# A change to a kernel

A Trainium2 kernel in raw Bass. Each change is traced through the code before it is run; then its result is given, and at the end why.

## The inputs

From the reference program:

~~~python
D_MODEL = 1024
BATCH = 1
SEQ = 1024
DEPTH = 1
D_MIX = D_MODEL
RET_HEADS = 4
RET_QK_DIM = 64
RET_V_DIM = 128
RET_QK = RET_HEADS * RET_QK_DIM
RET_WIDTH = RET_HEADS * RET_V_DIM
GDN_HEADS = 4
GDN_HEAD_DIM = 128
GDN_WIDTH = GDN_HEADS * GDN_HEAD_DIM
CONV_K = 4
CONV_CH = 3 * GDN_WIDTH
CHUNK = 128
ROPE_BASE = 10000.0
NORM_EPS = 1e-6
PEER_HEADS = 8
PEER_KEYS = 128
PEER_EXPERTS = PEER_KEYS * PEER_KEYS
PEER_QDIM = 256
PEER_HALF = PEER_QDIM // 2
PEER_TOPK = 16
PEER_BLOCK = 128
SPLITS = (RET_QK, RET_QK, RET_WIDTH, RET_WIDTH, GDN_WIDTH, GDN_WIDTH, GDN_WIDTH, GDN_WIDTH, GDN_HEADS, GDN_HEADS)
IN_COLS = sum(SPLITS)
kernel_name = 'hybrid_retention_gdn_peer'
_drawn_inputs = setup_inputs
def setup_inputs(seed: int = 0) -> dict:
    key = jax.random.key(seed)
    ks = jax.random.split(key, 16)
    f32 = jnp.float32
    def nrm(k, shape, scale):
        return jax.random.normal(k, shape, f32) * scale
    x = nrm(ks[0], (BATCH, SEQ, D_MODEL), 1.0)
    ln1_w = 1.0 + nrm(ks[1], (DEPTH, D_MODEL), 0.02)
    w_in = nrm(ks[2], (DEPTH, D_MODEL, IN_COLS), D_MODEL ** -0.5)
    ret_norm_w = 1.0 + nrm(ks[3], (DEPTH, RET_WIDTH), 0.02)
    conv_w = nrm(ks[4], (DEPTH, CONV_K, CONV_CH), CONV_K ** -0.5)
    A_log = jnp.log(jax.random.uniform(ks[5], (DEPTH, GDN_HEADS), f32, 1.0, 16.0))
    dt = jnp.exp(jax.random.uniform(ks[6], (DEPTH, GDN_HEADS), f32, np.log(1e-3), np.log(1e-1)))
    dt_bias = dt + jnp.log(-jnp.expm1(-dt))
    gdn_norm_w = 1.0 + nrm(ks[7], (DEPTH, GDN_HEAD_DIM), 0.02)
    w_out = nrm(ks[8], (DEPTH, D_MIX, D_MODEL), D_MIX ** -0.5)
    ln2_w = 1.0 + nrm(ks[9], (DEPTH, D_MODEL), 0.02)
    peer_wq = nrm(ks[10], (DEPTH, D_MODEL, PEER_HEADS * PEER_QDIM), D_MODEL ** -0.5)
    peer_keys = nrm(ks[11], (DEPTH, PEER_HEADS, 2, PEER_KEYS, PEER_HALF), PEER_HALF ** -0.5)
    peer_u = nrm(ks[12], (DEPTH, PEER_EXPERTS, D_MODEL), D_MODEL ** -0.5)
    peer_v = nrm(ks[13], (DEPTH, PEER_EXPERTS, D_MODEL), PEER_HEADS ** -0.5)
    lnf_w = 1.0 + nrm(ks[14], (D_MODEL,), 0.02)
    return {'x': x, 'ln1_w': ln1_w, 'w_in': w_in, 'ret_norm_w': ret_norm_w, 'conv_w': conv_w,
            'A_log': A_log, 'dt_bias': dt_bias, 'gdn_norm_w': gdn_norm_w, 'w_out': w_out,
            'ln2_w': ln2_w, 'peer_wq': peer_wq, 'peer_keys': peer_keys, 'peer_u': peer_u,
            'peer_v': peer_v, 'lnf_w': lnf_w}
def setup_inputs(seed=0):
    import zlib
    import numpy as np
    out = dict(_drawn_inputs(seed))
    spreads = {}
    factors = {'ret_norm_w': 43.566, 'gdn_norm_w': 40.732, 'lnf_w': 23.71, 'ln2_w': 17.854}
    for name, (base, spread) in spreads.items():
        noise = np.random.default_rng([zlib.crc32(name.encode()), seed]).standard_normal(out[name].shape)
        drawn = base * np.exp(spread * noise) if base else spread * noise
        out[name] = __import__('jax').numpy.asarray(drawn.astype(out[name].dtype))
    for name, factor in factors.items():
        out[name] = (out[name] * factor).astype(out[name].dtype)
    return out
~~~

## The kernel

This version passes the check below. Parts that the changes do not touch are left out, as marked.

~~~python
from contextlib import ExitStack
import concourse.bass as bass
import numpy as np
from concourse import mybir
ALU = mybir.AluOpType
ACT = mybir.ActivationFunctionType
AX = mybir.AxisListType.X
F32 = mybir.dt.float32
U32 = mybir.dt.uint32
P = 128
D = 1024
KT = D // P
SEQ = 1024
NCH = SEQ // P
H = 4
DV = 128
EPS = 1e-6
WB = 256
IN_BLOCKS, OUT_BLOCKS, Q_BLOCKS = 14, 4, 8
BLOCKS = IN_BLOCKS + OUT_BLOCKS + Q_BLOCKS
PH, TOPK, KEYS = 8, 16, 128
SLOTS = PH * TOPK
PAIRS = SLOTS // 2
STEPS = NCH * PAIRS
LAG = 1
RING = 10
DIAGS = 6
DOTS = 16
LEVELS = 7
LOWEST = -3.0e38
CANDS = 4 * TOPK + (TOPK - 4) * 4
# ... lines 32 to 38 stand in the diff
IN_NAMES = ("gk", "gq", "gv", "rqk", "rv", "rg", "gz")
LATE_NAMES, LATE_EVENTS = IN_NAMES[3:], ("qk_in", "vr_in", "gR_in", "gG_in")
AHEAD = {"start": (0,), "alone": (0,), "first": (0, 1), "second": ()}
def uses_of(kind):
    def projection(name, event, m=1, i=0):
# ... lines 44 to 50 stand in the diff
        if kind == "start":
            steps = {level + 1: names for level, names in steps.items()}
        made = own((f"P{i}", "inv_P", LEVELS - 1, i - 1)) + steps.get(i, [])
        if i < LEVELS - 1:
            made += own((f"Q{i}", "inv_T", LEVELS - 2, i - 1))
        return made + own((f"R{i}", "inv_TT", LEVELS, i))
    both = int(kind == "start")
    xT = projection("xT0", "hT", 2, both), projection("xT1", "hT", 2, 1)
    uses = [u for pair in zip(*xT) for u in pair]
    for i, name in ((1, "gk"), (0, "gq"), (2, "gv")):
        if i == (0 if kind == "start" else 1):
# ... lines 62 to 75 stand in the diff
    outs, h2T = own(("out0", "x2", 2, 0), ("out1", "x2", 2, 1)), own(("h2T0", "h2T", 2, both), ("h2T1", "h2T", 2, 1))
    rep = own(*[(f"rep{i}", "rep", 4, i) for i in range(4)])
    if kind == "start":
        uses += mT0 + mixed[1:] + mT1 + h2T + own(("q0a", "first_q", 1, 0), ("s0a", "first_s", 1, 0),
                                              ("q0b", "qT", 4, 0), ("s0b", "scores", 4, 0)) + rep
        for i in range(1, 4):
            uses += own((f"q{i}", "qT", 4, i), (f"s{i}", "scores", 4, i))
        return uses
    uses += mixed + mT0 + mT1 + outs + h2T
    for g in range(2):
        uses += own(*[(f"q{i}", "qT", 4, i) for i in (2 * g, 2 * g + 1)])
        uses += own(*[(f"s{i}", "scores", 4, i) for i in (2 * g, 2 * g + 1)])
    return uses + rep
KINDS = ("start", "alone", "first", "second")
USES = {kind: uses_of(kind) for kind in KINDS}
NUSES = {kind: len(USES[kind]) for kind in KINDS}
def started(per, n):
# ... lines 93 to 110 stand in the diff
def loads_of(buffer, k):
# ... lines 112 to 117 stand in the diff
        self.n, self.kind, self.pair = n, KIND[n], KIND[0:n].count("first")
        self.rows_loads = n + 1 - KIND[0:n + 1].count("second")
        self.set = int(self.kind == "second")
        self.ahead = AHEAD[self.kind]
# ... lines 122 to 133 stand in the diff
    return window(n)[1] - window(n)[0]
class Stream:
    def __init__(self, peer_turn, parts=1, known=lambda step: True):
        self.peer_turn, self.parts, self.known, self.done = peer_turn, parts, known, 0
    def __call__(self, place):
        end = min(place - 1e-6, STEPS + LAG)
        while (self.done + 1) / self.parts - 1 < end:
            if not self.known(self.done // self.parts):
                assert self.done // self.parts >= end
                break
            self.peer_turn(*(divmod(self.done, self.parts) if self.parts > 1 else (self.done,)))
            self.done += 1
def chunks(upto, route, mix):
    for n in range(-1, NCH):
        first, last = window(n)
        route(n, lambda f: upto(first + f * (last - first)))
# ... lines 150 to 158 stand in the diff
def build(nc, x, w, w_ab, keysT, uv_tab, cols, rows, head_rows, tables, rope, qdec, small, out):
    with ExitStack() as ctx:
        def sb(name, shape, dt=F32):
            return ctx.enter_context(nc.sbuf_tensor(name, [P, *shape], dt))
        def sem(name):
            return ctx.enter_context(nc.semaphore(name))
        tab = sb("tab", [TAB, P])
        ident, causal, ones = (tab[:, i, :] for i in range(3))
        level_mask = [tab[:, 3 + i, :] for i in range(LEVELS)]
        ret_decay = tab[:, 3 + LEVELS:3 + LEVELS + H, :]
# ... lines 169 to 172 left out
        lnT = sb("lnT", [2, KT])
# ... lines 174 to 180 left out
        w_ab_sb = sb("w_ab_sb", [KT, 2 * H])
        keys_sb = sb("keys_sb", [16, P])
        wbuf = [sb(f"wbuf{i}", [KT, WB]) for i in range(2)]
        acc = [sb(f"acc{i}", [D]) for i in range(2)]
        rowbuf = sb("rowbuf", [D])
        actT = sb("actT", [KT, P])
        actT_ahead = sb("actT_ahead", [KT, P])
        x_ahead = actT_ahead[:, :, :].rearrange("p k t -> p (k t)")
        qk_r = [sb(f"qk_r{i}", [2 * H, 2, 32]) for i in range(2)]
        v_r = [sb(f"v_r{i}", [H, DV]) for i in range(2)]
        gate_r = [sb(f"gate_r{i}", [H, DV]) for i in range(2)]
        gate_g = [sb(f"gate_g{i}", [H, DV]) for i in range(2)]
# ... lines 193 to 213 left out
        NT, attnT, T, TT, Pm, kbe, vb, kbT = (half(i) for i in range(8))
# ... lines 215 to 221 left out
        of_q, of_k, root = slice(64, 68), slice(68, 72), slice(72, 80)
# ... lines 223 to 226 left out
        top_v, top_if, best = piece(0, 16), piece(1, 16), piece(2, PH)
# ... lines 228 to 240 left out
        y_ps = [ctx.enter_context(nc.psum_tensor(f"y_ps{i}", [P, 512], F32)) for i in range(2)]
        per_chunk = {
            "ss1": 1, "sqrt1": 1, "rstd1": 1, "x_norm": 1, "rot": 1, "ret_qd": 1, "ret_out_ready": 1, "sqrt_ret": 1,
            "ret_mixed": 1, "conv_done": 3, "silu_conv": 3, "sq": 1, "beta_k": 1, "sp_in": 1, "exp_ab": 1,
            "ln_ab": 1, "beta_g": 1, "diff": 1, "kk_sums": 1, "exp_diff": 1, "small_exp": 1, "kst_scale": 1, "qd": 1,
            "kbe": 1, "T_init": 1, "gdn_ss": 1, "sqrt_gdn": 1, "mixed": 1, "ss2": 1, "sqrt2": 1, "rstd2": 1,
            "gated": PAIRS, "gelu": PAIRS, "y_sum": 2, "yss": 1, "sqrt_y": 1, "y_out": 1,
# ... lines 248 to 256 stand in the diff
        start_up, other_half = sem("start_up"), sem("other_half")
        w_loaded = [sem(f"w_loaded{i}") for i in range(2)]
        w_free = sem("w_free")
        early_loaded = [sem(f"early_loaded{i}") for i in range(RING)]
        uv_loaded = [sem(f"uv_loaded{i}") for i in range(RING)]
        u_used, v_used, diag_made = sem("u_used"), sem("v_used"), sem("diag_made")
        mix_chain, peer_chain = sem("mix_chain"), sem("peer_chain")
        late_in, rope_loaded = sem("late_in"), sem("rope_loaded")
# ... lines 265 to 275 stand in the diff
                eng.wait_ge(*event_before(name, n))
        def chosen(n, g):
            return sum(len(groups) for groups in GROUPS[0:n]) + g + 1
        def group_of(n, pair):
# ... lines 280 to 291 stand in the diff
                return wbuf[i][:, :, :], w_loaded[i]
            return uv[i][:, :, :].rearrange("p z (k c) -> p (z k) c", c=WB), early_loaded[i]
        block = ctx.enter_context(nc.Block())
        @block.sync
        def _(sp):
            sp.dma_start(rowbuf[:, :], x[0]).then_inc(x_loaded, 16)
            sp.dma_start(ident, tables[:, 0, :]).then_inc(first_in, 16)
            sp.dma_start(lnT[:, :, :], cols[:, 0:2 * KT].rearrange("p (z k) -> p z k", z=2)).then_inc(first_in, 16)
            loads = [0]
            def weights(blocks):
                for b in blocks:
                    k = loads[0]
                    loads[0] += 1
                    if earlier(k) is not None:
                        sp.wait_ge(*consumed(earlier(k)))
                    into, loaded = weight_home(k)
                    sp.dma_start(into, w[b]).then_inc(loaded, 16)
            weights(range(2))
            for dst, src in ((w_ab_sb[:, :, :], w_ab), (headsb[:, :], head_rows.partition_broadcast(P)),
                             (conv_w[:, :, :], cols[:, 2 * KT:2 * KT + 48].rearrange("p (c j) -> p c j", j=4)),
                             (tab[:, 1:, :], tables[:, 1:, :]), (normw[:, :], cols[:, 2 * KT + 48:])):
                sp.dma_start(dst, src).then_inc(const_in, 16)
            for n in range(NCH):
# ... lines 315 to 318 left out
                if c.kind == "first":
                    sp.dma_start(x_ahead, x[n + 1]).then_inc(ahead_loaded, 16)
                if c.kind != "second":
# ... lines 322 to 326 left out
                if n + 1 < NCH and KIND[n + 1] != "second":
# ... lines 328 to 330 left out
        def _(pool):
# ... lines 332 to 349 left out
        def _(pe):
            pe.wait_ge(first_in, 16 * N_FIRST)
            mm, tr = nc.tensor.matmul, nc.tensor.transpose
            def peer_turn(step):
# ... lines 354 to 361 left out
                for z in range(2):
                    for j in range(2):
                        i = 2 * s + j
                        done = mm(y_ps[z][64 * j:64 * j + 64, :], diag[:, i % DIAGS, :],
                                  uv[i % RING][:, 1, 512 * z:512 * z + 512], start=(s % PAIRS == 0),
                                  stop=(s % PAIRS == PAIRS - 1), skip_group_check=True)
                done.then_inc(v_used, 1)
            upto = Stream(peer_turn)
            used, blk = [0], [0]
            def take(n, name):
                u = used[0]
                assert ALL_USES[u][:2] == (n, name), (ALL_USES[u], n, name)
                used[0] += 1
                if u >= BANKS:
                    of, _, taken, _, i, ahead = ALL_USES[u - BANKS]
                    pe.wait_ge(*event(taken, of + ahead, i))
                return bank[u % BANKS]
            def given(ins):
                ins.then_inc(full, 1)
# ... lines 381 to 385 left out
            def weight_block():
                k = blk[0]
                blk[0] += 1
                at_, loaded = weight_home(k)
                pe.wait_ge(loaded, 16 * loads_of(BUFFER[k], k))
                return at_
            def project(n, name, product, sources, between):
                banks = [take(n, name + "+" * a) for a in range(len(sources))]
                for half_ in range(2):
                    wb = weight_block()
                    for b, src in zip(banks, sources):
# ... lines 397 to 399 left out
                        elif src is sources[-1]:
                            last.then_inc(w_free, 1)
# ... lines 402 to 407 left out
            def cols_product(b, half_, wb, src):
                for i in range(2):
                    o = P * (2 * half_ + i)
                    for k in range(KT):
                        last = mm(b[:, o:o + P], wb[:, k, P * i:P * i + P], src[:, k, :],
                                  start=(k == 0), stop=(k == KT - 1))
                return last
            def by_head(n, name, lhs, rhs):
                b = take(n, name)
                for h in range(H):
                    last = mm(b[:, P * h:P * h + P], lhs[:, h, :], rhs[:, h, :], start=True, stop=True)
                given(last)
            def all_rows(n, name, rhs):
                given(mm(take(n, name)[:, :], ones, rhs.rearrange("p h t -> p (h t)"), start=True, stop=True))
            def late_products():
                for i in range(4):
                    if i >= 2:
                        pe.wait_ge(*event(LATE_EVENTS[i - 2], 0))
                    for half_ in range(2):
                        wb = weight_block()
                        for k in range(KT):
                            last = mm(y_ps[i % 2][:, WB * half_:WB * half_ + WB], actT[:, k, :], wb[:, k, :],
                                      start=(k == 0), stop=(k == KT - 1))
                            if k == KT - 1:
                                last.then_inc(late_made if half_ else w_free, 1)
                            yield
                blocks = []
                for i in range(4):
                    if i % 2 == 0:
                        pe.wait_ge(*event(LATE_EVENTS[2 + i // 2], 0))
                    if i == 0:
                        pe.wait_ge(*event("mT", 0, 0))
                    blocks.append(weight_block())
                    for k in range(KT // 2):
                        out_product(blocks, i, k)
                        yield
                pe.wait_ge(*event("mT", 0, 1))
                for i in range(4):
                    for k in range(KT // 2, KT):
                        last = out_product(blocks, i, k)
                        if k == KT - 1:
                            last.then_inc(late_made if i % 2 else w_free, 1)
                        yield
# ... lines 451 to 456 stand in the diff
                for i, t in enumerate(tiles):
                    last = mm(b[:, P * i:P * i + P], qT[:, t, :], keys_sb[:, t, :], start=True, stop=True)
                given(last)
            def sub_scores(n, which):
                for j in which:
                    pe.wait_ge(*event("qT", n, j))
# ... lines 463 to 471 stand in the diff
                    for j in range(2):
                        if n == 0 and j == 1:
                            pe.wait_ge(other_half, 1)
                        transposes(n, f"xT{j}" + "+" * a,
                                   lambda i: rows_in[:, P * (4 * j + i):P * (4 * j + i) + P], 4)
                def gate_product(a, src):
                    b = take(n, "ab" + "+" * a)
# ... lines 479 to 491 stand in the diff
                for name in names:
                    project(n, name, cols_product if name in ("gq", "gk", "gv") else rows_product, projected, between)
                    if n == 0 and name == "gk":
                        pe.wait_ge(const_in, 16 * N_CONST)
                        gate_product(0, actT)
# ... lines 497 to 508 stand in the diff
                given(mm(take(n, "gc")[:, 0:H], causal, st[:, 20:24], start=True, stop=True))
                all_rows(n, "gc_row", T[:, :, :])
                pe.wait_ge(*event("silu_conv", n, 0))
                by_head(n, "kk", conv[:, 4:8, :], conv[:, 4:8, :])
                pe.wait_ge(*event("sq", n))
                b = take(n, "ss")
                for i in range(H):
                    last = mm(b[:, i:i + 1], norms[:, i, :], ones[:, 0:1], start=True, stop=True)
# ... lines 517 to 524 left out
                transposes(n, "vT", lambda i: conv[:, 8 + i, :], 4)
# ... lines 526 to 532 left out
                def ret_scores():
                    pe.wait_ge(*event("ret_qd", n))
                    b = take(n, "ret_s")
                    for h in range(H):
                        last = mm(b[:, P * h:P * h + P], retT[:, 2 + h // 2, :], ret_qz[:, h, :], start=True, stop=True)
                    given(last)
                def ret_out():
                    pe.wait_ge(*event("ret_s", n))
                    pe.wait_ge(*event("vr_in", n))
                    follows(pe, "ret_state", n)
                    b = take(n, "ret_out")
                    for h in range(H):
                        last = mm(b[:, P * h:P * h + P], ret_s[:, h, :], v_r[c.set][:, h, :], start=True, stop=(n == 0))
                        if n > 0:
                            last = mm(b[:, P * h:P * h + P], ret_qd[:, h, :], state_r[:, h // 2, :], start=False, stop=True)
                    given(last)
                    b = take(n, "ret_kv")
# ... lines 550 to 560 left out
                for i in range(1, LEVELS):
                    pe.wait_ge(*(event("inv_TT", n, 0) if i == 1 else event("inv_T", n, i - 2)))
                    if i == LEVELS - 1:
# ... lines 564 to 569 left out
                        pe.wait_ge(*event("inv_TT", n, i - 1))
# ... lines 571 to 582 left out
                    pe.wait_ge(*event("inv_TT", n, i - 1))
# ... lines 584 to 588 left out
                if n == 0:
                    pe.wait_ge(*event("ret_mixed", n))
                    mixed_transposes(0)
                pe.wait_ge(*event("inv_TT", n, LEVELS - 1))
# ... lines 593 to 617 left out
                pe.wait_ge(*event("mixed", n))
# ... lines 619 to 624 left out
                else:
                    pe.wait_ge(*event("ret_mixed", n))
# ... lines 627 to 669 left out
            def route(n, at):
                if n == 0:
                    rest_of_queries(at)
                elif n > 0:
                    steps = iter(range(1, 5))
# ... lines 675 to 686 left out
        def _(act):
            A = nc.scalar.activation
            def peer_turn(step):
                if step < STEPS:
# ... lines 691 to 693 left out
                    for j in range(2):
                        made = A(gated[:, step % 2, j, :], stack, ACT.Copy, scale=gate[n % 2][:, j, pair:pair + 1])
                    made.then_inc(S["gated"], 1)
                    act.wait_ge(u_used, 2 * step + 2)
                    d0 = 2 * step % DOTS
                    A(gelu[:, step % 2, :], dots[:, d0:d0 + 2], ACT.Gelu).then_inc(S["gelu"], 1)
# ... lines 700 to 703 left out
                    for j in range(2):
                        made = A(diag[:, (2 * step + j) % DIAGS, :], gated[:, step % 2, j, :], ACT.Copy,
                                 scale=gelu[:, step % 2, j:j + 1])
                    made.then_inc(diag_made, 1)
                if step % PAIRS == LAG and step > LAG:
                    finish(step // PAIRS - 1)
            def finish(n):
                act.wait_ge(*event("y_sum", n, 1))
                A(h2[n % 2][:, 0, :], acc[n % 2][:, :], ACT.Square, accum_out=st[:, 60:61]).then_inc(S["yss"], 1)
                act.wait_ge(*event("yss", n))
                A(st[:, 59:60], st[:, 60:61], ACT.Sqrt, bias=eps_col[:, 0:1], scale=1.0 / D).then_inc(S["sqrt_y"], 1)
                act.wait_ge(*event("y_out", n))
                act.dma_start(out[n], acc[n % 2][:, :]).then_inc(y_stored, 16)
            upto = Stream(peer_turn)
            def heads(ap):
                return ap[:, :].rearrange("p (h t) -> p h t", t=P)
            def put(name, use, dst, c, f=ACT.Copy, **kw):
                A(dst, heads(filled(act, use, c)), f, **kw).then_inc(S[name], 1)
            def columns(name, use, dst, scale, c):
                b = filled(act, use, c)
                for i in range(4):
                    last = A(dst(i), b[:, P * i:P * i + P], ACT.Copy, scale=scale(i))
                last.then_inc(S[name], 1)
            def inputs(c, at):
                n, ahead = c.n, c.ahead
                at(0.14)
                if n == 0:
                    act.wait_ge(start_up, 3)
                    A(st[:, 84:85], eps_col[:, 0:1], ACT.Sqrt)
                mine = slice(0, D // 2 if n == 0 else D)
                junk = actT[:, :, :].rearrange("p k t -> p (k t)")
                for a in ahead:
# ... lines 736 to 738 left out
                    else:
                        act.wait_ge(x_loaded, 16 * c.rows_loads)
                    A(junk, x_ahead if a else rowbuf[:, :], ACT.Square, accum_out=st[:, 61 * a:61 * a + 1]
                      ).then_inc(S["ss1"], 1)
                for a in ahead:
# ... lines 744 to 750 stand in the diff
                    A(rows_in[:, mine], rows_in[:, mine], ACT.Copy, scale=st[:, 61 * a + 2:61 * a + 3]
# ... lines 752 to 758 stand in the diff
                        columns("hT", f"xT{j}" + "+" * a, lambda i: (actT_ahead if a else actT)[:, 4 * j + i, :],
                                lambda i: lnT[:, 0, 4 * j + i:4 * j + i + 1], c)
                if n == 0:
                    act.wait_ge(const_in, 16 * N_CONST)
                    A(exp_a[:, :], a_log, ACT.Exp).then_inc(start_up, 1)
                def gates_in():
                    for a in ahead:
                        A(ab[a][:, :, :].rearrange("p a h -> p (a h)"), filled(act, "ab" + "+" * a, c)[:, 0:2 * H], ACT.Copy
                          ).then_inc(S["ab_in"], 1)
                at(first + 0.02)
                if n > 0:
                    gates_in()
                done = [0]
                def take_in(name, use, sets, f=ACT.Copy):
# ... lines 773 to 779 stand in the diff
                    take_in(f"conv_in{j}", use, [x_[:, 4 * j:4 * j + 4, 3:P + 3] for x_ in conv_in])
                    if n == 0 and use == "gk":
                        gates_in()
                        softplus(c)
                if c.kind == "start":
                    for dst, src in ((ret_qdec[:, :, :], qdec), (smalls[:, :], small),
                                     (keys_sb[:, :, :], keysT), (lnf_row[:, :], rows.partition_broadcast(P))):
                        act.dma_start(dst, src).then_inc(late_in, 16)
                    return
                follows(act, "ret_qd", n)
# ... lines 790 to 795 stand in the diff
                take_in("gG_in", "gz", [x_[:, :, :] for x_ in gate_g], ACT.Silu)
            def late_in_(i):
                into = (qk_r[0][:, :, :, :].rearrange("p (a h) z d -> p a (h z d)", a=4), v_r[0][:, :, :],
                        gate_r[0][:, :, :], gate_g[0][:, :, :])[i]
                act.wait_ge(late_made, i + 1)
                A(into, heads(y_ps[i % 2]), ACT.Copy if i < 2 else ACT.Silu).then_inc(S[LATE_EVENTS[i]], 1)
            def softplus(c):
                act.wait_ge(*event("ab_in", c.n))
                act.wait_ge(*event("sp_in", c.n))
                A(st[:, 8:12], st[:, 4:8], ACT.Exp)
                A(st[:, 12:16], ab[c.set][:, 1, :], ACT.Exp, scale=-1.0).then_inc(S["exp_ab"], 1)
                act.wait_ge(*event("exp_ab", c.n))
# ... lines 808 to 813 stand in the diff
                def roots():
                    b = filled(act, "ss", c)
                    A(st[:, root][:, 0:H], b[:, 0:H], ACT.Sqrt, bias=eps_col[:, 1:2], scale=float(DV))
                    act.wait_ge(*event("kk_sums", n))
                    A(st[:, root][:, H:2 * H], st[:, 88:92], ACT.Sqrt, bias=eps_col[:, 0:1]).then_inc(S["norm_in"], 1)
                def decays():
                    act.wait_ge(*event("diff", n))
                    A(cmask[:, :, :], cmask[:, :, :], ACT.Exp)
                    A(st[:, 36:44], st[:, 44:52], ACT.Exp).then_inc(S["exp_diff"], 1)
                    put("E", "gc_row", expg[:, :, :], c, ACT.Exp)
# ... lines 824 to 830 left out
                A(norms[:, 0:4, :], conv[:, 0:4, :], ACT.Square).then_inc(S["sq"], 1)
# ... lines 832 to 843 left out
                turn()
                turn()
                if n == 0:
                    late_in_(0)
# ... lines 848 to 858 stand in the diff
                    turn()
                def mixed_in(j):
                    columns("mT", f"mT{j}", lambda i: (actT if n > 0 else actT_ahead)[:, 4 * j + i, :],
                            lambda i: normw[:, H * j + i * (1 - j):H * j + i * (1 - j) + 1], c)
                if n == 0:
                    mixed_in(0)
                if n > 0:
                    put("wT", "wT", wT[:, :, :], c, scale=-1.0)
                if n == 0:
                    late_in_(3)
                turn()
                put("vnew", "vnew", vnew[:, :, :], c)
                if n == 0:
                    A(st[:, 84:85], eps_col[:, 0:1], ACT.Sqrt)
                turn()
                b = filled(act, "gdn_out", c)
                for h in range(H):
                    last = A(qdT[:, h, :], b[:, P * h:P * h + P], ACT.Square, scale=st[:, of_q][:, h:h + 1],
# ... lines 877 to 879 left out
                A(st[:, 32:36], st[:, 52:56], ACT.Sqrt, bias=eps_col[:, 0:1], scale=1.0 / DV).then_inc(S["sqrt_gdn"], 1)
# ... lines 881 to 889 left out
                for j in range(2 if n > 0 else 1):
                    columns("h2T", f"h2T{j}", lambda i: actT[:, 4 * j + i, :],
# ... lines 892 to 894 left out
                A(rowbuf[:, :], acc[n % 2][:, :], ACT.Square, accum_out=st[:, 0:1]).then_inc(S["ss2"], 1)
                act.wait_ge(*event("ss2", n))
                A(st[:, 1:2], st[:, 0:1], ACT.Sqrt, bias=eps_col[:, 0:1], scale=1.0 / D).then_inc(S["sqrt2"], 1)
# ... lines 898 to 902 left out
                if n == 0:
                    two(c, "first_q", "q0a", qT[:, 0:2, :])
# ... lines 905 to 915 left out
            def two(c, name, use, dst, scale=1.0):
                A(dst, heads(filled(act, use, c))[:, 0:2, :], ACT.Copy, scale=scale).then_inc(S[name], 1)
# ... lines 918 to 924 left out
            def gates(n, g):
                act.wait_ge(gate_in, chosen(n, g))
                some = slice(*GROUPS[n][g])
                A(best[:, some, :], best[:, some, :], ACT.Exp).then_inc(gate_exp, 1)
            def route(n, move):
                waiting = [((a + 0.8 * (z - a)) / PH, g) for g, (a, z) in enumerate(GROUPS[n])] if n > 0 else []
                if n == 0:
                    waiting = [(0.22, 1), (0.45, 2), (0.90, 3)]
                def at(f):
                    while waiting and waiting[0][0] <= f:
                        place, g = waiting.pop(0)
                        move(place)
                        gates(n, g)
                    move(f)
# ... lines 939 to 966 left out
        def _(dve):
# ... lines 968 to 1001 left out
            upto = Stream(peer_turn, 2, lambda step: step >= STEPS or step < chosen_pairs[0])
# ... lines 1003 to 1006 left out
            def heads(ap):
                return ap[:, :].rearrange("p (h t) -> p h t", t=P)
# ... lines 1009 to 1017 left out
            def mix(c, turn):
# ... lines 1019 to 1025 left out
                def convolve(part):
                    dve.wait_ge(*event(f"conv_in{part}", n))
                    for j in range(4):
                        for i in range(4 * part, 4 * part + 4):
                            src, dst = conv_in[c.set][:, i, j:j + P], conv[:, i, :]
# ... lines 1031 to 1049 left out
                def log_decays():
                    link(V.tensor_copy(st[:, 44:48], filled(dve, "gc", c)[:, 0:H]))
                    V.tensor_copy(st[:, 3:4], st[:, 44:45]).then_inc(S["gc_in"], 1)
# ... lines 1053 to 1056 left out
                    V.tensor_tensor(st[:, 48:52], heads(b)[:, :, P - 1], st[:, 44:48], ALU.subtract).then_inc(S["diff"], 1)
# ... lines 1058 to 1071 left out
                dve.wait_ge(*event("norm_in", n))
# ... lines 1073 to 1085 left out
                V.tensor_tensor(kbe[:, :, :], heads(b), by_head(st[:, 36:40]), ALU.mult).then_inc(S["kbe"], 1)
                V.tensor_tensor(kst[:, :, :], heads(b), by_head(st[:, 40:44]), ALU.mult).then_inc(S["kst"], 1)
                V.tensor_tensor(vb[:, :, :], heads(filled(dve, "vT", c)), by_head(st[:, 24:28]), ALU.mult
                                ).then_inc(S["vb"], 1)
                turn()
                V.tensor_tensor(NT[:, :, :], heads(filled(dve, "kk", c)), kbT[:, :, :], ALU.mult).then_inc(S["NT"], 1)
                dve.wait_ge(*event("NT", n))
# ... lines 1093 to 1096 left out
                dve.wait_ge(*event("E", n))
# ... lines 1098 to 1103 left out
                def ret_rotations():
# ... lines 1105 to 1108 left out
                    q1, q2 = qk_r[c.set][:, :, 0, :], qk_r[c.set][:, :, 1, :]
# ... lines 1110 to 1147 left out
                def ret_group_norm():
# ... lines 1149 to 1156 left out
                    dve.wait_ge(*event("gR_in", n))
                    V.tensor_tensor(rowbuf[:, 0:512], ret_s[:, :, :].rearrange("p h d -> p (h d)"),
                                    gate_r[c.set][:, :, :].rearrange("p h d -> p (h d)"), ALU.mult
                                    ).then_inc(S["ret_mixed"], 1)
# ... lines 1161 to 1165 left out
                V.tensor_copy(T[:, :, :], heads(filled(dve, "T1", c))).then_inc(S["inv_TT"], 1)
                turn()
                for i in range(1, LEVELS - 1):
# ... lines 1169 to 1175 left out
                    V.tensor_tensor(TT[:, :, :], TT[:, :, :], heads(filled(dve, f"R{i}", c)), ALU.subtract
                                    ).then_inc(S["inv_TT"], 1)
                    turn()
                i = LEVELS - 1
                V.tensor_copy(Pm[64:128, :, 0:64], heads(filled(dve, f"P{i}", c))[64:128, :, 0:64]).then_inc(S["inv_P"], 1)
                turn()
                corner = TT[0:64, :, 64:128]
                V.tensor_tensor(corner, corner, heads(filled(dve, f"R{i}", c))[0:64, :, 64:128], ALU.subtract
                                ).then_inc(S["inv_TT"], 1)
# ... lines 1185 to 1193 left out
                dve.wait_ge(*event("gG_in", n))
# ... lines 1195 to 1201 left out
                V.tensor_copy(st[:, 3:4], st[:, 28:29]).then_inc(S["mixed"], 1)
# ... lines 1203 to 1206 left out
                for j in range(2):
                    turn()
                    turn()
                    if n == 0:
                        dve.wait_ge(late_made, 5 + j)
                        made = y_ps[j]
                    else:
                        made = filled(dve, f"out{j}", c)
                    V.tensor_tensor(x2[:, 512 * j:512 * j + 512], made[:, :],
# ... lines 1216 to 1227 left out
                for _ in range(3):
                    turn()
            def route(n, at):
                ahead = Chunk(n + 1).ahead if n + 1 < NCH else ()
                def reciprocals():
                    for a in ahead:
                        dve.wait_ge(*event("sqrt1", n + 1 + a))
                        V.reciprocal(st[:, 61 * a + 2:61 * a + 3], st[:, 61 * a + 1:61 * a + 2]).then_inc(S["rstd1"], 1)
                if n < 0:
                    reciprocals()
                    other = slice(D // 2, D)
                    dve.wait_ge(*event("rstd1", 0))
                    V.tensor_scalar(rowbuf[:, other], rowbuf[:, other], st[:, 2:3], None, ALU.mult).then_inc(other_half, 1)
                    dve.wait_ge(first_in, 16 * N_FIRST)
# ... lines 1242 to 1248 stand in the diff
                    before, here = costs[0] - cost, costs[0]
                    at(here / (2 * costs[1]))
                    if before < early * 2 * costs[1] <= here:
                        reciprocals()
                def top16(tiles, src, vals, index, cost):
                    for o in (0, 8):
                        for t in tiles:
                            last = V.max(vals(t)[:, o:o + 8], src(t))
                        link(last)
                        piece(cost)
                        for t in tiles:
                            last = V.max_index(index(t)[:, o:o + 8], vals(t)[:, o:o + 8], src(t))
                        if o == 0:
                            for t in tiles[:len(tiles) // 2]:
                                V.match_replace(src(t), vals(t)[:, 0:8], src(t), LOWEST)
                            piece(1.5 * cost)
                            for t in tiles[len(tiles) // 2:]:
                                last = V.match_replace(src(t), vals(t)[:, 0:8], src(t), LOWEST)
                        link(last)
                        piece(cost if o else 0.7 * cost)
                for g, (a, z) in enumerate(GROUPS[n]):
# ... lines 1270 to 1275 left out
                    halves, mine, here4 = slice(2 * a, 2 * z), slice(TOPK * a, TOPK * z), slice(52, 52 + nh)
# ... lines 1277 to 1280 left out
                    heads4 = slice(a, z)
# ... lines 1282 to 1305 left out
                    for part in range(2):
# ... lines 1307 to 1309 left out
                        index = top_if[:, halves, :].rearrange("p (h z) k -> p h z k", z=2)[:, :, part, :]
# ... lines 1311 to 1316 left out
                    for q, j, into, of in quarters:
                        places = [sel[of, part, mine].rearrange("p (s q) -> p q s", q=2)[:, q, :] for part in range(2)]
# ... lines 1319 to 1387 left out
~~~

## The check

Each version is built for the chip and then run in the instruction-level simulator with its race detector on. The run must end, and the outputs must be finite and agree with the reference within bounds. A version can fail by a data race, a semaphore race, a deadlock, NaN or inf, wrong values, a read of memory that it has not written, or a refusal by the build. The simulator fills memory that was never written with NaN and refuses most reads of bytes that still belong to an earlier tile. The race detector takes semaphore waits and drains, with what follows from them, as order. Queue order serves between TensorE's matmuls and transposes, except in the row-tile case below; on another engine it does not order a compute instruction's write after an earlier compute instruction's read, whatever the distance. It also counts as data races, when nothing orders them, two engines on one PSUM bank and 32-partition quadrant, reads included; two matmuls from different row tiles of one tiling mode into one bank and quadrant; and two Pool instructions in which different Q7 cores both read or both write the same 16 partitions, the cores being counted from each operand's start partition. A wait on an engine's compute instruction covers its earlier compute instructions. Most reads of SBUF or PSUM bytes last written under another tensor's name are refused, padding included.

## Change 1, to the kernel above

~~~diff
--- before.py
+++ after.py
@@ -32,7 +32,7 @@
 TAB = 1 + 1 + 1 + LEVELS + H
 BANKS = 6
 KIND = ["start", "alone"] + ["first", "second"] * ((NCH - 2) // 2)
-GROUPS = [[(0, 1), (1, 2), (2, 4), (4, PH)] if n == 0 else [(0, 2), (2, 4), (4, PH)] if n < 3 else [(0, 3), (3, PH)]
+GROUPS = [[(0, 1), (1, 2), (2, 4), (4, PH)] if n == 0 else [(0, 2), (2, 4), (4, PH)] if n in (1, 2, 4, 6, 7) else [(0, 3), (3, PH)]
           for n in range(NCH)]
 EARLY = ["w0", "w1"] + [f"uv{i}" for i in (8, 9, 0, 1, 2, 3, 4, 5, 6, 7)]
 BUFFER = [EARLY[k % len(EARLY)] for k in range(BLOCKS)]
@@ -44,7 +44,12 @@
         ahead = AHEAD[kind]
         return [(name + "+" * a, event, m, i, a) for a in ahead]
     def own(*uses):
-        return [(*u, 0) for u in uses]
+        return [(*u, 0)[0:5] for u in uses]
+    def gates(name):
+        if kind != "first" or name is None:
+            return []
+        half_in, whole_in = {"r": ("gR_half", "gR_in"), "g": ("gG_half", "gG_in")}["r" if name[0] == "r" else "g"]
+        return [(name, half_in, 1, 0)] if name[2] == "0" else [(name, whole_in, 1, 0, 1)]
     def level(i):
         steps = {1: own(("retT", "retT", 1, 0)), 2: own(("ret_s", "ret_s", 1, 0)),
                  3: own(("ret_out", "ret_norm", 1, 0), ("ret_kv", "ret_state", 1, 0))}
@@ -62,14 +67,14 @@
             uses += projection("ab", "ab_in")
         uses += projection(name, f"conv_in{i}")
     if kind != "start":
-        for name, event in zip(LATE_NAMES, LATE_EVENTS):
+        for name, event in zip(LATE_NAMES[0:2 if kind == "first" else 4], LATE_EVENTS):
             uses += projection(name, event)
     uses += own(("gc", "gc_in", 1, 0), ("gc_row", "E", 1, 0), ("kk", "NT", 1, 0), ("ss", "norm_in", 1, 0),
                 ("kT", "kst", 1, 0), ("qk", "attn", 1, 0), ("beta_row", "NT", 1, 0),
-                ("vT", "vb", 1, 0),
-                ("T1", "inv_TT", LEVELS, 0))
+                ("vT", "vb", 1, 0), *gates("rg0"),
+                ("T1", "inv_TT", LEVELS, 0), *gates("rg1"))
     for i in range(1, LEVELS):
-        uses += level(i)
+        uses += level(i) + own(*gates({1: "gz0", 2: "gz1"}.get(i)))
     mixed = own(("wT", "wT", 1, 0), ("vnew", "vnew", 1, 0), ("gdn_out", "gdn_norm", 1, 0),
                 ("gdn_kv", "gdn_state", 1, 0))
     mT0, mT1 = own(("mT0", "mT", 2, 0)), own(("mT1", "mT", 2, 1))
@@ -93,18 +98,28 @@
     return sum(per[KIND[m]] for m in range(n))
 ALL_USES = [(n, *u) for n in range(NCH) for u in USES[KIND[n]]]
 PLACE = {(n, u[0]): started(NUSES, n) + i for n in range(NCH) for i, u in enumerate(USES[KIND[n]])}
+GATE_USES = ("rg0", "rg1", "gz0", "gz1")
+IN_TURN = {use: i for i, use in enumerate(use for use in PLACE if use[1] not in GATE_USES)}
 def last_fills():
     places = []
     for n, kind in enumerate(KIND):
         if kind == "start":
-            places += [None if name in LATE_NAMES else PLACE[n, name] for name in IN_NAMES] + [None, None]
-            places += [PLACE[n, name] for name in ("q0b", "q1", "q2", "q3")]
+            places += [None if name in LATE_NAMES else (n, name) for name in IN_NAMES] + [None, None]
+            places += [(n, name) for name in ("q0b", "q1", "q2", "q3")]
             continue
         if kind != "second":
-            places += [PLACE[n, name + "+" * (kind == "first")] for name in IN_NAMES]
-        places += [PLACE[n, name] for name in ("out0", "out1", "q0", "q1", "q2", "q3")]
+            places += [(n, name + "+" * (kind == "first")) for name in IN_NAMES[0:5]]
+            places += [(n, name + "1" * (kind == "first")) for name in IN_NAMES[5:7]]
+        places += [(n, name) for name in ("out0", "out1", "q0", "q1", "q2", "q3")]
     return places
-LAST_FILL = last_fills()
+def even_fills():
+    places = []
+    for n, kind in enumerate(KIND):
+        if kind != "second":
+            places += [None] * 5 + [(n, name + "0") if kind == "first" else None for name in IN_NAMES[5:7]]
+        places += [None] * 6
+    return places
+LAST_FILL, EVEN_FILL = last_fills(), even_fills()
 BUFFER += [f"w{k % 2}" for k in range(BLOCKS, 2 * len(LAST_FILL))]
 def earlier(k):
     return max((i for i in range(k) if BUFFER[i] == BUFFER[k]), default=None)
@@ -112,6 +127,7 @@
     return sum(b == buffer for b in BUFFER[0:k + 1])
 LAST_EARLY = {i: max((k for k, b in enumerate(BUFFER) if b == f"uv{i}"), default=None) for i in range(RING)}
 FILL = {4: 4, 5: 2, 7: 8, 8: 2, **{mark: 4 for mark in range(9, 21)}, 21: 3, 22: 3, 23: 10}
+GATE_FILL = {mark: 8 for mark in range(6, 14)}
 FIRST_Q = IN_BLOCKS + OUT_BLOCKS
 class Chunk:
     def __init__(self, n):
@@ -122,12 +138,13 @@
 PIECES = ([2, 2.3, 1.7, 1, 1.6, 1.2, 2, 1.5]
           + [1.2, 0.8, 0.7, 0.8, 1.3, 0.8, 1.2, 0.8, 0.7, 0.8, 0.5, 0.8] + [0.6, 0.8, 1.4, 0.6]
           + [1.15, 1.15, 1.15, 1.15] + [0.8, 0.8] + [1.15, 1.15, 1.15, 1.15])
-WINDOW = {"first": (16, 14), "second": (12, 8), None: (12, 8)}
+GATED = [p + 0.75 * (i in GATE_FILL) for i, p in enumerate(PIECES)]
+WINDOW = {"first": (20, 14), "second": (10, 11), None: (10, 10)}
 def window(n):
     if n < 0:
         return -1, -1
     if n < 3:
-        return ((-3, 22), (55, 83), (118, 138))[n]
+        return ((-3, 22), (55, 82), (119, 140))[n]
     before, after = WINDOW[KIND[n + 1] if n + 1 < NCH else None]
     return PAIRS * n - before, PAIRS * n + after
 def length(n):
@@ -150,9 +167,10 @@
         upto(last)
         if n + 1 < NCH:
             span, mark = window(n + 1)[0] - last, [0]
+            pieces = GATED if KIND[n + 1] == "first" else PIECES
             def turn():
                 mark[0] += 1
-                upto(last + span * sum(PIECES[0:mark[0]]) / sum(PIECES))
+                upto(last + span * sum(pieces[0:mark[0]]) / sum(pieces))
             mix(Chunk(n + 1), turn)
             assert mark[0] == len(PIECES), (n, mark)
     upto(STEPS + LAG)
@@ -248,9 +266,9 @@
         }
         for _, e, m, _, _ in USES["start"] + USES["alone"]:
             per_chunk[e] = m
-        S = {e: sem(e) for e in per_chunk}
+        S = {e: sem(e) for e in (*per_chunk, "gR_half", "gG_half")}
         gate_in, gate_exp, routed, weighed = sem("gate_in"), sem("gate_exp"), sem("routed"), sem("weighed")
-        full = sem("bank_full")
+        full, gates_made = sem("bank_full"), sem("gates_made")
         late_made = sem("late_made")
         ahead_loaded, x2_loaded = sem("ahead_loaded"), sem("x2_loaded")
         const_in, x_loaded, y_stored = sem("const_in"), sem("x_loaded"), sem("y_stored")
@@ -265,11 +283,17 @@
         N_FIRST, N_CONST, N_LATE = 2, 5, 4
         first_in = sem("first_in")
         def event(name, n, i=0):
+            if name in ("gR_half", "gG_half"):
+                return S[name], KIND[0:n].count("first") + 1
             return S[name], n * per_chunk[name] + i + 1 - (name == "wT")
         def event_before(name, n):
             return S[name], n * per_chunk[name]
+        def fill_of(n, name):
+            if name in GATE_USES:
+                return gates_made, 4 * KIND[0:n].count("first") + GATE_USES.index(name) + 1
+            return full, IN_TURN[n, name] + 1
         def filled(eng, name, c):
-            eng.wait_ge(full, PLACE[c.n, name] + 1)
+            eng.wait_ge(*fill_of(c.n, name))
             return bank[PLACE[c.n, name] % BANKS]
         def follows(eng, name, n):
             if n > 0:
@@ -280,12 +304,14 @@
             return next((g for g, (a, _) in enumerate(GROUPS[n]) if a * TOPK // 2 == pair), None)
         def consumed(k):
             if k == FIRST_Q:
-                return full, PLACE[0, "q0a"] + 1
+                return fill_of(0, "q0a")
+            if k % 2 == 0 and EVEN_FILL[k // 2] is not None:
+                return fill_of(*EVEN_FILL[k // 2])
             if k % 2 == 0:
-                return w_free, k // 2 + 1 - (k > FIRST_Q)
+                return w_free, EVEN_FILL[0:k // 2 + 1].count(None) - (k > FIRST_Q)
             if LAST_FILL[k // 2] is None:
                 return late_made, k // 2 - 2
-            return full, LAST_FILL[k // 2] + 1
+            return fill_of(*LAST_FILL[k // 2])
         def weight_home(k):
             i = int(BUFFER[k][-1])
             if BUFFER[k][0] == "w":
@@ -451,6 +477,17 @@
             def out_product(blocks, i, k):
                 return mm(y_ps[i // 2][:, WB * (i % 2):WB * (i % 2) + WB], actT_ahead[:, k, :], blocks[i][:, k, :],
                           start=(k == 0 and i % 2 == 0), stop=(k == KT - 1), skip_group_check=True)
+            def gates_late(c):
+                n = c.n
+                for name in ("rg0", "rg1", "gz0", "gz1"):
+                    b = take(n, name)
+                    wb = weight_block()
+                    for a, src in enumerate((actT, actT_ahead)):
+                        for k in range(KT):
+                            last = mm(b[:, WB * a:WB * a + WB], src[:, k, :], wb[:, k, :], start=(k == 0), stop=(k == KT - 1))
+                            if k == KT - 1 and a:
+                                last.then_inc(gates_made, 1)
+                            yield
             late = late_products()
             def scores_of(n, name, tiles):
                 b = take(n, name)
@@ -463,9 +500,10 @@
                     scores_of(n, f"s{j}", range(4 * j, 4 * j + 4))
             def inputs(c, at):
                 n = c.n
-                names = IN_NAMES[0:3] if c.kind == "start" else IN_NAMES
+                names = IN_NAMES[0:{"start": 3, "first": 5}.get(c.kind, 7)]
                 projected = [actT, actT_ahead][0:len(c.ahead)]
-                at(0.22 if n < 2 else 0.26)
+                early = 0 if n < 2 else 7 / length(n - 1)
+                at(early or 0.22)
                 for a in c.ahead:
                     pe.wait_ge(*event("x_norm", n + a))
                     rows_in = x_ahead if a else rowbuf
@@ -479,13 +517,13 @@
                     for k in range(KT):
                         last = mm(b[:, 0:2 * H], src[:, k, :], w_ab_sb[:, k, :], start=(k == 0), stop=(k == KT - 1))
                     given(last)
-                first = 0.25 if n < 2 else 0.29
+                first = 0.25 if n < 2 else 8 / length(n - 1)
                 at(first)
                 for a, src in zip(c.ahead, projected):
                     pe.wait_ge(*event("hT", n + a, 1))
                     if n > 0:
                         gate_product(a, src)
-                products, done = 14 * len(projected), [0]
+                products, done = 2 * len(names) * len(projected), [0]
                 def between():
                     done[0] += 1
                     at(first + (1 - first) * done[0] / products)
@@ -497,12 +535,16 @@
             def mix(c, dealt):
                 n = c.n
                 marks = [0]
+                of_gates = gates_late(c)
                 def turn():
                     dealt()
                     marks[0] += 1
                     if n == 0:
                         for _ in range(FILL.get(marks[0], 0)):
                             next(late)
+                    if c.kind == "first":
+                        for _ in range(GATE_FILL.get(marks[0], 0)):
+                            next(of_gates)
                 turn()
                 turn()
                 pe.wait_ge(*event("beta_g", n))
@@ -744,7 +786,7 @@
                     act.wait_ge(*event("ss1", n + a))
                     A(st[:, 61 * a + 1:61 * a + 2], st[:, 61 * a:61 * a + 1], ACT.Sqrt, bias=eps_col[:, 0:1], scale=1.0 / D
                       ).then_inc(S["sqrt1"], 1)
-                at(0.20 if n < 2 else 0.24)
+                at(0.20 if n < 2 else 6.3 / length(n - 1))
                 for a in ahead:
                     rows_in = x_ahead if a else rowbuf[:, :]
                     act.wait_ge(*event("rstd1", n + a))
@@ -752,7 +794,7 @@
                       ).then_inc(S["x_norm"], 1)
                 if n == 0:
                     act.wait_ge(first_in, 16 * N_FIRST)
-                first = 0.25 if n < 2 else 0.29
+                first = 0.25 if n < 2 else 8 / length(n - 1)
                 at(first - 0.02)
                 for a in ahead:
                     for j in range(2 if n > 0 else 1):
@@ -773,7 +815,7 @@
                     done[0] += 1
                     for a in ahead:
                         ready = done[0] - (0.25 if len(ahead) > 1 and a == 0 else 0)
-                        at(first + (1 - first) * min(1, (ready + 0.15) / 7))
+                        at(first + (1 - first) * min(1, (ready + 0.15) / (5 if c.kind == "first" else 7)))
                         put(name, use + "+" * a, sets[a], c, f)
                 follows(act, "conv_done", n)
                 for j, use in ((1, "gk"), (0, "gq"), (2, "gv")):
@@ -790,6 +832,8 @@
                 take_in("qk_in", "rqk", [x_[:, :, :, :].rearrange("p (a h) z d -> p a (h z d)", a=4) for x_ in qk_r])
                 follows(act, "ret_state", n)
                 take_in("vr_in", "rv", [x_[:, :, :] for x_ in v_r])
+                if c.kind == "first":
+                    return
                 follows(act, "ret_mixed", n)
                 take_in("gR_in", "rg", [x_[:, :, :] for x_ in gate_r], ACT.Silu)
                 follows(act, "mixed", n)
@@ -808,6 +852,13 @@
                 A(st[:, 16:20], st[:, 8:12], ACT.Ln, bias=1.0).then_inc(S["ln_ab"], 1)
             def mix(c, turn):
                 n = c.n
+                def gates_block(name, into, signal):
+                    b = filled(act, name, c)
+                    half_ = slice(2 * int(name[2]), 2 * int(name[2]) + 2)
+                    for a in c.ahead:
+                        made = A(into[a][:, half_, :], heads(b)[:, 2 * a:2 * a + 2, :], ACT.Silu)
+                        if a or signal[3:] == "in":
+                            made.then_inc(S[signal], 1)
                 def conv_silu(j, place):
                     act.wait_ge(*event("conv_done", n, place))
                     A(conv[:, 4 * j:4 * j + 4, :], conv[:, 4 * j:4 * j + 4, :], ACT.Silu).then_inc(S["silu_conv"], 1)
@@ -848,11 +899,21 @@
                 turn()
                 later = int(n == 0)
                 for i in range(1, LEVELS):
+                    if c.kind == "first" and i == 1:
+                        follows(act, "ret_mixed", n)
+                        gates_block("rg0", gate_r, "gR_half")
                     if i == 1 + later:
                         put("retT", "retT", retT[:, :, :], c)
                     if n == 0 and i in (3, 5):
                         late_in_(i // 2)
                     turn()
+                    if c.kind == "first" and i == 1:
+                        gates_block("rg1", gate_r, "gR_in")
+                    if c.kind == "first" and i == 2:
+                        follows(act, "mixed", n)
+                        gates_block("gz0", gate_g, "gG_half")
+                    if c.kind == "first" and i == 3:
+                        gates_block("gz1", gate_g, "gG_in")
                     if i == 3 + later:
                         act.wait_ge(*event("ret_out_ready", n))
                         A(st[:, 28:32], mv[:, :, 1], ACT.Sqrt, bias=eps_col[:, 0:1]).then_inc(S["sqrt_ret"], 1)
@@ -1242,7 +1303,7 @@
                     half_columns(0, "xT1", "hT")
                     return
                 costs, some = [0, 37.9], [0]
-                early = 0.22 if n > 0 else 0.37
+                early = 5.9 / length(n) if n > 0 else 0.37
                 def piece(cost):
                     cost *= len(some) / 4
                     costs[0] += cost
~~~

### Trace

1. Hunks, in order.
 - GROUPS: chunks 4, 6, 7 go from two to three groups.
 - uses_of: `own` keeps five fields. `gates` adds bank uses rg0, rg1, gz0, gz1 in "first" chunks and drops rg/gz projections from their inputs.
 - Tables: IN_TURN, LAST_FILL as keys, EVEN_FILL.
 - GATE_FILL (marks 6 to 13), GATED, WINDOW and the window bounds.
 - `chunks`: picks `pieces`.
 - Semaphores `gR_half`, `gG_half`, `gates_made`; `event`, `fill_of`, `filled`, `consumed`.
 - PE: `gates_late`, shorter inputs, new places, `of_gates` in turn.
 - ACT: new places, early return in inputs, `gates_block`. DVE: new `early`.

2. Uses. `(*u, 0)[0:5]` gives ("rg0","gR_half",1,0,0), and ("rg1","gR_in",1,0,1) keeps ahead = 1. Numbering from gc = 0 in a "first" chunk: kk 2, ss 3, kT 4, qk 5, beta_row 6, vT 7, rg0 8, T1 9, rg1 10, P1 11, retT 12, Q1 13, R1 14, gz0 15, P2 16, ret_s 17, Q2 18, R2 19, gz1 20, P3 21, ret_out 22, ret_kv 23, Q3 24, R3 25, P4 26. `own(*gates(None))` is empty, and `gates` returns `[]` when `kind != "first"`, so the other kinds gain nothing.

3. Does the generator yield the right number of times? Each name yields 2*8 = 16 times, 64 in all. GATE_FILL is 8 marks of 8 = 64. The first `next` of mark 6 takes rg0, of mark 8 rg1, of mark 10 gz0, of mark 12 gz1. No `next` meets StopIteration. The sixteenth step puts `then_inc(gates_made, 1)` on the last matmul before it yields.

4. Does `take` meet its assertion? It needs mark 6 between vT and T1, 8 between T1 and P1, 10 after R1, 12 after R2. PE's turns there stand in lines left out. ACT's printed code has two turns per level, and its reads come before the first turn of i=1, then after the first turn of i=1, 2, 3. If eight marks precede the level loop (PIECES is laid out 8 + 12 + ...), those reads fall after marks 8, 9, 11, 13, each just after the last fill of its name at 7, 9, 11, 13. The printed side is consistent; the rest cannot be read.

5. Counts. `full` is raised only by `given`. The gate products do not use it, and IN_TURN omits exactly the four gate names, so `IN_TURN + 1` stays equal to the count. `gates_made` for the first "first" chunk, n=2, runs 1 to 4; for n=4, 5 to 8; `fill_of` gives 4*count + index + 1. Why a second semaphore? rg1's product spans mark 9 inside level 1, so its completion falls out of use order; the separate count absorbs that.

6. Events. gates_block rg0: `signal[3:]` is "half", so only a=1 increments, to 1, 2, 3 over n=2, 4, 6. `event` gives count + 1, equal. rg1: "in" increments for a=0 and a=1, raising gR_in from n to n+2. DVE in chunk n waits n+1, met by the a=0 write, with both rg0 writes earlier on ACT and so covered. Chunk n+1 waits n+2. The bank wait for rg1 is event("gR_in", n+1) = n+2, after both halves are read. gG runs alike.

7. Bank waits, for a cycle.
 - rg0 waits kk (NT), T1 waits ss, rg1 waits kT, P1 waits qk: all older consumers.
 - R1 (14) waits rg0, gR_half. ACT reads rg0 before its i=1 retT copy; it needs gates_made from PE mark 7 and the previous chunk's ret_mixed.
 - P2 (16) waits rg1, read after ACT mark 9; PE completes it in mark 9's fill. P3 (21) waits gz0, read after mark 11. P4 (26) waits gz1, read after mark 13.
 - gz0 waits T1 and gz1 waits R1, both DVE work with no need of gz0 or gz1.
 DVE's `gR_in` wait is in the group norm; sqrt_ret is issued at i=3, after gR_in was raised. No printed cycle.

8. PSUM accumulation. Columns 0:256 finish with stop at k=7 before 256:512 start. The Trainium skill's PSUM page says a start clears bits over the bank but not data, so the finished half survives. ACT reads only after `gates_made`, with both halves complete, so no bank is shared by two engines in time.

9. Values. Weight order in a "first" chunk stays gk, gq, gv, rqk, rv (10 blocks), then rg0, rg1, gz0, gz1, then out. Block rg0 holds columns 0:256, which are heads 0 and 1; ACT writes `into[a][:, 0:2, :]` from `heads(b)[:, 2*a:2*a+2, :]`, shape [128,2,128] on both sides. Block 1 goes to heads 2:4. Each half-bank belongs to its token chunk. Correct.

10. Weight buffers. EVEN_FILL and LAST_FILL both have 13 entries for start, alone and first, and 6 for second. w_free is raised once per even block except the gate ones and q0a; `EVEN_FILL[0:k//2+1].count(None) - (k > FIRST_Q)` counts just that. gz0's load waits for rg0's last matmul and gz1's for rg1's; the out blocks wait for gz0 and gz1. SP therefore stalls until marks 7 and 9 of mix. Could an SP DMA queued behind them be needed earlier, such as rope? Its place is in lines left out (315 to 318, 322 to 326); no failure is shown.

11. Late reads of actT and actT_ahead. Who overwrites them? ACT's mT copies into actT come after filled(mT0), a PE product issued after mark 13; a wait on it covers the earlier gate matmuls. actT_ahead aliases x_ahead, loaded at the next "first" chunk; before that SP waits for out and q blocks of chunks n and n+1, whose consumption is later on PE than the gate reads. Ordered. x_ahead's own DMA for this chunk precedes hT. Closed.

12. gate_r and gate_g rewrite. `follows(act, "ret_mixed", n)` before rg0 covers DVE's read by chunk n-1 of set 1 and by n-2 of set 0 at n=4 and 6, and the reads of set 0 by both earlier chunks at n=2. `follows(act, "mixed", n)` does it for gate_g. The later halves follow on the same engine.

13. Windows and groups. Lengths: route 1 is 27, 2 is 21, 3 is 34, 4 is 21, 5 is 34, 6 is 21, 7 is 20. Group 0 of chunk 4 is done near 246 + 21/4 = 251.25, before 256; group 1 near 256.5, before 272; group 2 by 267, before 288. Chunk 3 with (0,3): 172 + 12.75 = 184.75 < 192, then 206 < 216. Chunk 1: 61.75 < 64. Chunk 2: 124.25 < 128. Chunk 7: 443 < 448. DVE's `known` assertion is not met.

14. Input pacing on route 3: ACT sqrt behind 5.5 (0.14*34 = 4.8 is already passed there), DVE reciprocals from 5.9, ACT norm at 6.3, PE transposes at 7, copies near 8. On route 1: 5.5, 5.9, 6.3, 7, 8, with ACT's wait for the first group at 5.4, ahead of the sqrt; DVE passes the reciprocals and that group near 6.75 without needing ACT's norm. PE products = 2*5*2 = 20, and ACT's divisor is 5 to match. `early` uses length(n) on DVE and length(c.n-1) elsewhere, the same window.

15. Turns: GATED keeps 34 entries, so `mark[0] == len(PIECES)` is unchanged. Three semaphores are added and no buffer.

16. Forecast: pass. The riskiest new access is PE's late read of actT and actT_ahead, closed by ACT's mT copies and SP's later loads both waiting on PE work behind the gate products. What remains open is PE's hidden mark positions against the use order (a build assertion) and the hidden SP order (a deadlock); the printed marks on ACT agree with the intended places.

Verdict before the run: it passes the check (chance of passing: 85 in 100).

### Result

The version passed the check. It also gave the right result on a Trainium2 chip.

## Why change 1 passed

A near version deadlocked:

~~~text
DeadlockException: Deadlock detected!
simulate(): machine quiescent with 53 timeline(s) still parked — deadlock:
  core 0 I-1176: parked on SemWait { wait: SyncWait { sync_type: semaphore, id: 212, ant_name: Some("v_used"), wait_mode: sem_ge_imm, wait_value: Some(89), wait_reg: None }, receive_overhead_ns: 8 }
  core 0 I-13623: parked on SemWait { wait: SyncWait { sync_type: semaphore, id: 211, ant_name: Some("u_used"), wait_mode: sem_ge_imm, wait_value: Some(184), wait_reg: None }, receive_overhead_ns: 8 }
[cut]
~~~

From that version to this one (the hunks that bear on the fault; 6 others are left out):

~~~diff
--- before.py
+++ after.py
@@ -71,10 +70,10 @@
         for name, event in zip(LATE_NAMES[0:2 if kind == "first" else 4], LATE_EVENTS):
             uses += projection(name, event)
-    uses += own(("gc", "gc_in", 1, 0), ("gc_row", "E", 1, 0), ("kk", "NT", 1, 0), ("ss", "norm_in", 1, 0), *gates("rg0"),
+    uses += own(("gc", "gc_in", 1, 0), ("gc_row", "E", 1, 0), ("kk", "NT", 1, 0), ("ss", "norm_in", 1, 0),
                 ("kT", "kst", 1, 0), ("qk", "attn", 1, 0), ("beta_row", "NT", 1, 0),
-                ("vT", "vb", 1, 0), *gates("rg1"),
-                ("T1", "inv_TT", LEVELS, 0))
+                ("vT", "vb", 1, 0), *gates("rg0"),
+                ("T1", "inv_TT", LEVELS, 0), *gates("rg1"))
     for i in range(1, LEVELS):
-        uses += level(i)
+        uses += level(i) + own(*gates({1: "gz0", 2: "gz1"}.get(i)))
     mixed = own(("wT", "wT", 1, 0), ("vnew", "vnew", 1, 0), ("gdn_out", "gdn_norm", 1, 0),
                 ("gdn_kv", "gdn_state", 1, 0))
~~~

The easiest place to break is the six-bank rotation: `take` makes each use wait for the reader of the use six earlier. In this version `*gates("rg0")` stands after vT. From gc = 0, vT is use 7 and reuses the bank of gc_row (use 1), released by ACT's `put("E", "gc_row", ...)`. The use that waits for kk (use 2, event NT) is rg0 (8), which DVE does not need in order to reach NT.

In the near version rg0 followed ss. That made rg0 use 4 and vT use 8, so PE's vT waited for NT. DVE, however, issues `heads(filled(dve, "vT", c))` for vb, then `turn()`, and only then multiplies `filled(dve, "kk", c)` and raises `S["NT"]`. PE waits for NT, and DVE waits for vT before it can produce NT: a cycle on every schedule.

The message does not name this pair. It fits: `u_used` at 184 is ACT's `2 * step + 2` at step 91, inside chunk 2's mix, which starts at 82 in this version (the near version's window is not printed), and DVE, stuck at vT, would issue no more peer work. The wait for `v_used` at 89 is likely downstream. The deciding rule comes from the code: a bank's releasing event must not lie behind a read of the fill that waits for it.

The trace in hindsight. Step 7 came nearest to deciding it: its listed bank distances recount correctly (rg0 on kk, T1 on ss, rg1 on kT, P1 on qk). It left out kT to vT, and so never set vT against gc_row or DVE's order of vb before NT, the pair on which the near version hangs. In this version beta_row and vT keep their old distances because rg0 comes after them. "No printed cycle" holds.

Step 4 rested on PE turns in left-out lines, and step 10 on SP's left-out order. The pass settles both doubts for the simulator: the `take` assertion held and SP's order did not hang. The right result on the chip is one run of the same program.

To carry over. When a use is inserted into a rotation of banks, recompute for every later use within one rotation which event it now waits for, and check that the engine raising that event does not first read the waiting fill.
